# A change to a kernel

A Trainium2 kernel in Tile for eight cores. Each change is traced through the code before it is run; then its result is given, and at the end why.

## The inputs

From the reference program:

~~~python
D_MODEL = 1024
BATCH = 1
SEQ = 1024
DEPTH = 1
MIX_WIDTH = D_MODEL
HEAD_DIM = 64
NSA_HEADS = 8
NSA_KV_GROUPS = 2
HEADS_PER_GROUP = NSA_HEADS // NSA_KV_GROUPS
NSA_WIDTH = NSA_HEADS * HEAD_DIM
KV_WIDTH = NSA_KV_GROUPS * HEAD_DIM
CONV_WIDTH = MIX_WIDTH - NSA_WIDTH
CONV_GROUPS = CONV_WIDTH // HEAD_DIM
CONV_K = 3
CMP_STRIDE = 16
CMP_BLOCK = 2 * CMP_STRIDE
CMP_HIDDEN = 128
SLC_BLOCK = 64
SLC_TOPK = 8
WINDOW = 256
Q_BLOCK = 64
FORCE_BONUS = 1.0e4
N_BUCKETS = 32
MAX_DISTANCE = 128
MEM_HEADS = 4
MEM_HEAD_DIM = 64
MEM_WIDTH = MEM_HEADS * MEM_HEAD_DIM
MEM_LEN = 256
FFN_HIDDEN = -(-8 * D_MODEL // (3 * 256)) * 256
RMS_EPS = 1e-6
NEG_INF = -1e30
IN_SIZES = (NSA_WIDTH,) + (KV_WIDTH,) * 6 + (3 * NSA_HEADS,) + (CONV_WIDTH,) * 3
IN_WIDTH = sum(IN_SIZES)
IN_SPLITS = tuple(int(s) for s in np.cumsum(IN_SIZES)[:-1])
kernel_name = "hymba_nsa_shortconv_hybrid"
_drawn_inputs = setup_float32
def setup_float32(seed: int = 0) -> dict:
    key = jax.random.key(0)
    ks = jax.random.split(key, 24)
    f32 = jnp.float32
    nrm = lambda k, shape, fan_in: jax.random.normal(k, shape, f32) * fan_in ** -0.5
    gain = lambda k, shape: 1.0 + 0.05 * jax.random.normal(k, shape, f32)
    return {
        "x": jax.random.normal(ks[0], (BATCH, SEQ, D_MODEL), f32),
        "mem": jax.random.normal(ks[1], (BATCH, MEM_LEN, D_MODEL), f32),
        "rel_bias": 0.3 * jax.random.normal(ks[2], (NSA_HEADS, N_BUCKETS), f32),
        "norms": gain(ks[3], (DEPTH, 6, D_MODEL)),
        "mem_norm": gain(ks[4], (DEPTH, D_MODEL)),
        "gn_nsa": gain(ks[5], (DEPTH, NSA_WIDTH)),
        "gn_conv": gain(ks[6], (DEPTH, CONV_WIDTH)),
        "w_in": nrm(ks[7], (DEPTH, D_MODEL, IN_WIDTH), D_MODEL),
        "w_out": nrm(ks[8], (DEPTH, MIX_WIDTH, D_MODEL), MIX_WIDTH),
        "cmp_pe": 0.1 * jax.random.normal(ks[9], (DEPTH, CMP_BLOCK, HEAD_DIM), f32),
        "cmp_k_w1": nrm(ks[10], (DEPTH, CMP_BLOCK * HEAD_DIM, CMP_HIDDEN), CMP_BLOCK * HEAD_DIM),
        "cmp_k_w2": nrm(ks[11], (DEPTH, CMP_HIDDEN, HEAD_DIM), CMP_HIDDEN),
        "cmp_v_w1": nrm(ks[12], (DEPTH, CMP_BLOCK * HEAD_DIM, CMP_HIDDEN), CMP_BLOCK * HEAD_DIM),
        "cmp_v_w2": nrm(ks[13], (DEPTH, CMP_HIDDEN, HEAD_DIM), CMP_HIDDEN),
        "conv_w": nrm(ks[14], (DEPTH, CONV_K, CONV_WIDTH), CONV_K),
        "mem_wq": nrm(ks[15], (DEPTH, D_MODEL, MEM_WIDTH), D_MODEL),
        "mem_wkv": nrm(ks[16], (DEPTH, D_MODEL, 2 * MEM_WIDTH), D_MODEL),
        "mem_wo": nrm(ks[17], (DEPTH, MEM_WIDTH, D_MODEL), MEM_WIDTH),
        "ffn_wg": nrm(ks[18], (DEPTH, D_MODEL, FFN_HIDDEN), D_MODEL),
        "ffn_wu": nrm(ks[19], (DEPTH, D_MODEL, FFN_HIDDEN), D_MODEL),
        "ffn_wd": nrm(ks[20], (DEPTH, FFN_HIDDEN, D_MODEL), FFN_HIDDEN),
    }
def setup_float32(seed=0):
    import zlib
    import numpy as np
    out = dict(_drawn_inputs(seed))
    spreads = {}
    factors = {}
    for name, (base, spread) in spreads.items():
        noise = np.random.default_rng([zlib.crc32(name.encode()), seed]).standard_normal(out[name].shape)
        drawn = base * np.exp(spread * noise) if base else spread * noise
        out[name] = __import__('jax').numpy.asarray(drawn.astype(out[name].dtype))
    for name, factor in factors.items():
        out[name] = (out[name] * factor).astype(out[name].dtype)
    return out
def setup_inputs():
    return {k: jnp.asarray(v).astype(jnp.bfloat16) for k, v in setup_float32(0).items()}
~~~

## The kernel

This version passes the check below. Parts that the changes do not touch are left out, as marked.

~~~python
import math
import numpy as np
import ml_dtypes
import concourse.bass as bass
from concourse import mybir
BF = mybir.dt.bfloat16
F32 = mybir.dt.float32
ACT = mybir.ActivationFunctionType
ALU = mybir.AluOpType
AX = mybir.AxisListType
NEG = -1e30
NB16 = ml_dtypes.bfloat16
BOFF = 1040
BLEN = 2048
def input_shard_spec():
    return {}
def _bucket(dist):
    n = np.maximum(dist, 0)
    nf = np.maximum(n, 1).astype(np.float32)
    large = 16 + (np.log(nf / np.float32(16)) / np.float32(math.log(128 / 16)) * np.float32(16)).astype(np.int32)
    large = np.minimum(large, 31)
    return np.where(n < 16, n, large)
def _tables():
    ident = np.eye(128, dtype=np.float32)
# ... lines 25 to 37 left out
    tab = np.zeros((8, 128, 40), np.float32)
# ... lines 39 to 41 left out
    for pid in range(8):
# ... lines 43 to 64 left out
def kernel(tc, ins, outs):
    nc = tc.nc
    from contextlib import ExitStack
    es = ExitStack()
    E = mybir.EngineType
    with es:
        with tc.manual_schedule(engines={E.PE, E.Activation, E.DVE, E.SP, E.Pool}):
            _body(tc, nc, ins, outs, es)
def _body(tc, nc, ins, outs, es):
# ... lines 74 to 82 left out
    d_ind = nc.inline_tensor(ind_np.astype(NB16), name="t_ind")
    pid = nc.partition_id()
    V, S, G, T, SY = nc.vector, nc.scalar, nc.gpsimd, nc.tensor, nc.sync
    cst = es.enter_context(tc.sbuf_pool(name="cst", bufs=1))
    wk = es.enter_context(tc.sbuf_pool(name="wk", bufs=2))
    wp = es.enter_context(tc.sbuf_pool(name="wp", bufs=12))
    ps_ctx = tc.psum_pool(name="ps", bufs=2)
    ps = ps_ctx.__enter__()
    dr = es.enter_context(tc.tile_pool(name="dr", bufs=1, space=bass.MemoryType.DRAM))
    def s1(name):
        return ps.tile([128, 512], F32, name=name, tag="s1")
    def s2(name):
        return ps.tile([128, 1024], F32, name=name, tag="s2")
    def so(name):
        return ps.tile([128, 512], F32, name=name, tag="o")
    def sT(name):
        return ps.tile([128, 1024], BF, name=name, tag="s1")
    SYNC = mybir.DependencyInfo(mybir.DependencyClass.Sync, mybir.DependencyReason.DATA)
    def after(a, b):
        tc.add_manual_dep(a.ins, b.ins.name, SYNC, reason="order")
    wq_list = []
    def wdma(out, in_, lag=3):
        d = SY.dma_start(out=out, in_=in_)
        if len(wq_list) >= lag:
            after(d, wq_list[-lag])
        wq_list.append(d)
        return d
    def ct(name, shape, dt=BF, tag=None):
        return cst.tile(shape, dt, name=name, tag=tag or name)
# ... lines 112 to 114 left out
    ident = cpk[:, 0:128]
# ... lines 116 to 118 left out
    tab = cpk[:, 400:480].bitcast(F32)
    oh = ct("oh", [33, BLEN], tag="biasP")
    S.dma_start(out=oh[:], in_=d_oh[:, :])
    colsA = ct("colsA", [48, 128])
    S.dma_start(out=colsA[:], in_=ins["norms"][0].rearrange("r (k p) -> (r k) p", p=128))
    SY.dma_start(out=xm[:], in_=x[bass.ds(pid * 128, 128), :])
    mine0 = ct("mine0", [128, 2, 2, 128], tag="mine0")
    for v, nm in enumerate(("cmp_k_w1", "cmp_v_w1")):
        SY.dma_start(out=mine0[:, v], in_=ins[nm][0, bass.ds(pid * 256, 256), :].rearrange("(c p) h -> p c h", p=128))
    SY.dma_start(out=cpk[:], in_=d_pack[bass.ds(pid, 1), :, :].rearrange("a p c -> (a p) c"))
    xh = ct("xh", [18, 1024], tag="C")
    S.dma_start(out=xh[0:2, :], in_=x[bass.ds((pid * 128 + 1022) % 1024, 2), :])
    S.dma_start(out=xh[2:18, :], in_=x[bass.ds((pid * 128 + 128) % 1024, 16), :])
    S.preload_act_table_set("natural_log_exp_and_others")
    rbT = ct("rbT", [33, 8])
    G.memset(rbT[32:33, :], 1.0)
    G.dma_start(out=rbT[0:32, :], in_=ins["rel_bias"].rearrange("h b -> b h"), allow_slow_non_contiguous=True)
    colsB = ct("colsB", [48, 128])
    G.memset(colsB[:], 0.0)
    G.dma_start(out=colsB[28:44, :], in_=ins["cmp_pe"][0].rearrange("(c r) d -> c (r d)", r=2))
    w_in = ins["w_in"][0].rearrange("(k p) c -> p k c", p=128)
    def wt(shape, name):
        return wp.tile(shape, BF, name=name, tag="w")
    wkvh = []
    for hk in range(2):
        t = wt([128, 4, 792], "wkv%d" % hk)
        wdma(t[:], w_in[:, hk * 4:hk * 4 + 4, 512:1304])
        wkvh.append(t)
    cw1 = wt([128, 8, 512], "cw1")
    every1 = ct("every1", [128, 15, 512], tag="ev")
    every2 = ct("every2", [64, 8, 32])
    every3 = ct("everym", [128, 8, 128])
    cc_ctx = tc.collective(replica_groups=[list(range(8))], shared_outs=[cw1[:], every1[:, 7:15, :], every2[:], every3[:]], sems=4)
    cc = cc_ctx.__enter__()
    cc.remote_dma_broadcast_einops(cw1[:], mine0.rearrange("p v c h -> p (v c h)"), remote_sem=cc.sems[3], repeat="R p f -> S p R f")
    G.dma_start(out=colsB[0:8, :], in_=ins["mem_norm"][0].rearrange("(k p) -> k p", p=128))
    G.dma_start(out=colsB[8:12, :], in_=ins["gn_nsa"][0].rearrange("(k p) -> k p", p=128))
    G.dma_start(out=colsB[12:16, :], in_=ins["gn_conv"][0].rearrange("(k p) -> k p", p=128))
    G.dma_start(out=colsB[16:28, :], in_=ins["conv_w"][0].rearrange("r (k p) -> (r k) p", p=128))
    cw2 = ct("cw2", [128, 2, 64])
    G.dma_start(out=cw2[:, 0, :], in_=ins["cmp_k_w2"][0])
    G.dma_start(out=cw2[:, 1, :], in_=ins["cmp_v_w2"][0])
    mrow = ct("mrow", [32, 1024], tag="vsel")
    G.dma_start(out=mrow[:], in_=ins["mem"][0, bass.ds(pid * 32, 32), :])
    kaug = ct("kaug", [80, 2, 8, 128])
    for g in range(2):
        G.dma_start(out=kaug[64:80, g, :, :], in_=d_ind[:, :].rearrange("j (p k) -> j p k", p=8))
    G.memset(every1[:, 0:7, :].bitcast(mybir.dt.uint32), 0)
    rhsC = ct("rhsC", [128, 2, 128])
    wz = ct("wz", [128, 512])
    V.memset(wz[:], 0.0)
    def warm(ap, n):
        for _ in range(n):
            T.matmul(ap, lhsT=wz[:, 0:128], rhs=wz[:], start=True, stop=True, skip_group_check=True)
    eps = ct("eps", [128, 1], F32)
    V.memset(eps[:], 1e-6)
    ones = ct("ones", [128, 1])
    V.memset(ones[:], 1.0)
    pwz = so("pwz")
    warm(pwz[:], 10)
    kvP = ct("kvP", [128, 2, 3, 72])
    V.memset(kvP[:, :, 2, :], 0.0)
    junk = ct("junk", [128, 1024])
    junk2 = ct("junk2", [128, 512])
    def mean_sq(name, src, W, P=128):
        ss = ct(name, [128, 2], F32)
        H = src.shape[1] // 2
        S.activation(junk[0:P, 0:H], src[:, 0:H], ACT.Square, scale=1.0 / math.sqrt(W), accum_out=ss[0:P, 0:1])
        V.scalar_tensor_tensor(junk2[0:P, 0:H], src[:, H:2 * H], 1.0 / W, src[:, H:2 * H], ALU.mult, ALU.mult, accum_out=ss[0:P, 1:2])
        V.tensor_scalar(ss[0:P, 1:2], ss[0:P, 1:2], 1e-6, None, ALU.add)
        return ss
    def rs_of(name, ss, P=128, a=0):
        r = ct(name, [128, 1], F32)
        t = ct(name + "t", [128, 1], F32)
        S.activation(t[0:P], ss[0:P, a:a + 1], ACT.Ln, bias=ss[0:P, 1 - a:2 - a])
        S.activation(r[0:P], t[0:P], ACT.Exp, scale=-0.5)
        return r, t
    rx, _ = rs_of("rx", mean_sq("ssx", xm, 1024))
    xn = ct("xn", [128, 1024], tag="A")
    V.tensor_scalar(xn[:], xm[:], rx[:], None, ALU.mult)
    colsT = ct("colsT", [128, 96], F32)
    pcol = sT("pcol")
    T.transpose(pcol[:, 0:48], colsA[:], ident[0:48, 0:48])
    V.tensor_copy(colsT[:, 0:48], pcol[:, 0:48])
    rh, _ = rs_of("rh", mean_sq("ssh", xh[0:18, :], 1024, 18), 18)
    xT = ct("xT", [128, 8, 146])
# ... lines 205 to 218 left out
    def proj(ks):
        for k in ks:
            for i, (c, o) in enumerate(((256, 0), (512, 128), (384, 512), (640, 640))):
                wv = wkvh[k // 4][:, k % 4, c:c + 128]
                xv = xT[:, k, 2:130]
                T.matmul(pk[:, o:o + 128], lhsT=wv if i < 2 else xv, rhs=xv if i < 2 else wv,
                         start=(k == 0 and i % 2 == 0), stop=(k == 7), skip_group_check=True)
    def projc(ks):
        for k in ks:
            for v in range(2):
                for g in range(2):
                    for par in range(2):
                        c = v * 128 + g * 64
                        T.matmul(pcv[par * 64:par * 64 + 64, v, g, :], lhsT=wkvh[k // 4][:, k % 4, c:c + 64],
                                 rhs=xT[:, k, 2 + par:146:2], start=(k == 0 and v == 0 and g == 0), stop=(k == 7), skip_group_check=True)
    proj(range(4))
    pxh = sT("pxh")
    pxhv = pxh[:, 0:144].rearrange("p (k c) -> p k c", k=8)
    for k in range(8):
        T.transpose(pxhv[:, k, :], xhn[:, k * 128:(k + 1) * 128], ident[0:18, 0:18])
    V.tensor_tensor(xT[:, :, 0:2], pxhv[:, :, 0:2], g0.broadcast_to([128, 8, 2]), ALU.mult)
    V.tensor_tensor(xT[:, :, 130:146], pxhv[:, :, 2:18], g0.broadcast_to([128, 8, 16]), ALU.mult)
    bsb = ct("bsb", [8, BLEN], tag="H")
    for i in range(4):
        pb = so("pb%d" % i) if i % 2 == 0 else sT("pb%d" % i).bitcast(F32)
        T.matmul(pb[0:8, 0:512], lhsT=rbT[:], rhs=oh[:, i * 512:(i + 1) * 512], start=True, stop=True)
        S.copy(bsb[:, i * 512:(i + 1) * 512], pb[0:8, 0:512])
        if i == 0:
            projc(range(4))
    mine1 = ct("mine1", [128, 512])
    proj(range(4, 8))
    m1a = S.copy(mine1[:, 0:256], pk[:, 0:256])
    m1b = V.tensor_copy(mine1[:, 256:512], pk[:, 512:768])
    cc.remote_dma_broadcast_einops(every1[:, 7:15, :], mine1[:], remote_sem=cc.sems[0], repeat="R p f -> S p R f")
    projc(range(4, 8))
    V.tensor_copy(kvP[:, :, 0:2, :], pcv)
    pcolb = sT("pcolb")
    T.transpose(pcolb[:, 0:48], colsB[:], ident[0:48, 0:48])
    V.tensor_copy(colsT[:, 48:96], pcolb[:, 0:48])
    for v in range(2):
        V.tensor_copy(kvP[:, v, 2, 0:16], colsT[:, 76:92])
    wq = wt([128, 8, 512], "wq")
    for i in range(2):
        wdma(wq[:, 4 * i:4 * i + 4], w_in[:, 4 * i:4 * i + 4, 0:512], lag=2)
    dbias = dr.tile([8, BLEN], BF, name="dbias")
    SY.dma_start(out=dbias[:], in_=bsb[:])
    dfull = dbias[:, :]
    cmpb = ct("cmpb", [64, 8, 128])
    src = bass.AP(tensor=dfull.tensor, offset=dfull.offset + BOFF - 31 - 1008 + pid * 128, ap=[[16, 64], [BLEN, 8], [1, 128]])
    SY.dma_start(out=cmpb[:], in_=src)
    cc.wait_inc(cc.sems[3], 16, acquire=[cw1[:]])
    ph = so("ph")
    warm(ph[:], 4)
    phv = ph[:, 0:48].rearrange("p (v g n) -> p v g n", v=2, g=3)
    for v in range(2):
        for c in range(16):
            T.matmul(phv[:, v], lhsT=cw1[:, c // 2, v * 256 + (c % 2) * 128:v * 256 + (c % 2) * 128 + 128], rhs=kvP[:, v, :, c:c + 57:8], start=(c == 0), stop=(c == 15))
    cvb = ct("cvb", [128, 2], F32)
    V.tensor_copy(cvb[:].unsqueeze(2), phv[:, :, 2, 0:1])
    hh = ct("hh", [128, 2, 16], F32)
    V.tensor_tensor(hh.rearrange("p v (g n) -> p v g n", g=2), phv[:, :, 0:2, :],
                    cvb[:].unsqueeze(2).unsqueeze(3).broadcast_to([128, 2, 2, 8]), ALU.add)
    h2 = ct("h2", [128, 2, 16], F32)
    V.tensor_tensor(h2[:], hh[:], hh[:], ALU.mult)
    CU = 2.0 * math.sqrt(2.0 / math.pi)
    V.tensor_scalar(h2[:], h2[:], -0.044715 * CU, -CU, ALU.mult, ALU.add)
    V.tensor_tensor(h2[:], h2[:], hh[:], ALU.mult)
    V.tensor_scalar(h2[:], h2[:], 80.0, None, ALU.min)
    he = ct("he", [128, 2, 16], F32)
    S.activation(he[:], h2[:], ACT.Exp)
    V.tensor_scalar(he[:], he[:], 1.0, None, ALU.add)
    V.reciprocal(he[:], he[:])
    gTc = ct("gTc", [128, 2, 16])
    V.tensor_tensor(gTc[:], hh[:], he[:], ALU.mult)
    warm(pk[:, 0:512], 9)
    for v in range(2):
        T.matmul(ph[0:64, 64 + 16 * v:80 + 16 * v], lhsT=cw2[:, v, :], rhs=gTc[:, v, :], start=True, stop=True)
    mine2 = ct("mine2", [64, 32])
    m2 = V.tensor_copy(mine2[:], ph[0:64, 64:96])
    cc.remote_dma_broadcast_einops(every2[:], mine2[:], remote_sem=cc.sems[1], repeat="R p f -> S p R f")
    pg = so("pg")
    for k in range(8):
        T.matmul(pg[:, 0:24], lhsT=xT[:, k, 2:130], rhs=wkvh[k // 4][:, k % 4, 768:792], start=(k == 0), stop=(k == 7))
    gate = ct("gate", [128, 8, 3], F32)
    gatef = gate.rearrange("p h b -> p (h b)")
    V.tensor_scalar(gatef, pg[:, 0:24], -1.0, 80.0, ALU.mult, ALU.min)
    S.activation(gatef, gatef, ACT.Exp)
    V.tensor_scalar(gatef, gatef, 1.0, None, ALU.add)
    V.reciprocal(gatef, gatef)
    rm, _ = rs_of("rm", mean_sq("ssm", mrow[0:32, :], 1024, 32), 32)
    mn = ct("mn", [32, 1024], tag="acc")
    V.tensor_scalar(mn[:], mrow[:], rm[0:32], None, ALU.mult)
    pmT = sT("pmT")
    pmTv = pmT[:, 0:256].rearrange("p (k c) -> p k c", k=8)
    for k in range(8):
        T.transpose(pmTv[:, k, :], mn[:, k * 128:(k + 1) * 128], ident[0:32, 0:32])
    memT = ct("memT", [128, 8, 32])
    V.tensor_tensor(memT[:], pmTv, colsT[:, 48:56].unsqueeze(2).broadcast_to([128, 8, 32]), ALU.mult)
    biasP = ct("biasP", [128, 8, 256], tag="biasP")
    src = bass.AP(tensor=dfull.tensor, offset=dfull.offset + BOFF - 127, ap=[[1, 128], [BLEN, 8], [1, 256]])
    d = SY.dma_start(out=biasP[:], in_=src)
    after(d, m2)
    wcv = w_in[:, :, 1304:2840].rearrange("p k (j c) -> p k j c", j=3)
    wconv = [wt([128, 8, 512], "wc%d" % i) for i in range(3)]
    for mh in range(2):
        for i in range(3):
            wdma(wconv[i][:, :, mh * 256:mh * 256 + 256], wcv[:, :, i, mh * 256:mh * 256 + 256])
# ... lines 326 to 341 left out
    for i, r in enumerate((1, 3, 5)):
        gb.append(ct("gb%d" % i, [128, 1024]))
        wdma(gb[i][:], ins["norms"][0, r:r + 1, :].broadcast_to([128, 1024]))
    wgd = ins["ffn_wg"][0].rearrange("(k p) c -> p k c", p=128)
    wud = ins["ffn_wu"][0].rearrange("(k p) c -> p k c", p=128)
# ... lines 347 to 349 left out
    def load_gu(b):
        n = 512 if b < 5 else 256
        tg = wt([128, 8, n], "wg%d" % b)
        for j in range(2):
            wdma(tg[:, 4 * j:4 * j + 4], wgd[:, 4 * j:4 * j + 4, b * 512:b * 512 + n])
        tu = wt([128, 8, n], "wu%d" % b)
        for j in range(2):
            wdma(tu[:, 4 * j:4 * j + 4], wud[:, 4 * j:4 * j + 4, b * 512:b * 512 + n])
        gts.append(tg)
        uts.append(tu)
    def load_d(b):
        nt = 4 if b < 5 else 2
        td = wt([128, nt, 1024], "wd%d" % b)
        for j in range(nt // 2):
            wdma(td[:, 2 * j:2 * j + 2], wdd[:, b * 4 + 2 * j:b * 4 + 2 * j + 2, :])
        dts.append(td)
    qaug = ct("qaug", [80, 8, 128], tag="qaug")
    pq = so("pq")
    warm(pq[:], 3)
    for k in range(8):
        for m in range(4):
            T.matmul(pq[:, m * 128:(m + 1) * 128], lhsT=wq[:, k, m * 128:(m + 1) * 128], rhs=xT[:, k, 2:130],
                     start=(k == 0 and m == 0), stop=(k == 7), skip_group_check=True)
    kwin = ct("kwin", [64, 2, 3, 128])
    vwin = ct("vwin", [128, 3, 128])
    vsel = ct("vsel", [128, 8, 128])
    cc.wait_inc(cc.sems[0], 16, acquire=[every1[:, 7:15, :]])
    for g in range(2):
        V.tensor_copy(kwin[:, g], every1[g * 64:g * 64 + 64, bass.ds(pid + 5, 3), 128:256])
    V.tensor_copy(vwin[:], every1[:, bass.ds(pid + 5, 3), 384:512])
    for g in range(2):
        V.tensor_copy(kaug[0:64, g], every1[g * 64:g * 64 + 64, bass.ds(pid, 8), 0:128])
    G.memset(rhsC[:], 0.0)
    G.tensor_copy(vsel[:], every1[:, bass.ds(pid, 8), 256:384])
    pqv = pq.rearrange("p (m q) -> p m q", m=4)
    V.tensor_scalar(biasP[:, :, 128:256], biasP[:, :, 128:256], tab[:, 33:34], None, ALU.add)
    V.tensor_scalar(qaug[0:64, 0:8:2, :], pqv[0:64], 0.125, None, ALU.mult)
    S.mul(qaug[0:64, 1:8:2, :], pqv[64:128], 0.125)
    pcm = so("pcm")
    pcmv = pcm.rearrange("p (h n) -> p h n", h=8)
    for h in range(8):
        T.matmul(pcmv[:, h, :], lhsT=cmpb[:, h, :], rhs=jflip[0:64, 64:128], start=(h == 0), stop=False, skip_group_check=True)
    cc.wait_inc(cc.sems[1], 16, acquire=[every2[:]])
    kvc = ct("kvc", [64, 2, 2, 64])
    V.tensor_copy(kvc.rearrange("p v g (r n) -> p (v g) r n", r=8),
                  every2[:].rearrange("p r (c n) -> p c r n", n=8))
    for h in range(8):
        T.matmul(pcmv[:, h, :], lhsT=qaug[0:64, h, :], rhs=kvc[:, 0, h // 4, :], start=False, stop=True, skip_group_check=True)
    mc = ct("mc", [128, 8], F32)
    ec = ct("ec", [128, 8, 64], F32)
    G4 = [slice(0, 4), slice(4, 8)]
    V.tensor_reduce(mc[:], pcmv, axis=AX.X, op=ALU.max)
    for hs in G4:
        V.tensor_tensor(ec[:, hs], pcmv[:, hs], mc[:, hs].unsqueeze(2).broadcast_to([128, 4, 64]), ALU.subtract)
        S.activation(ec[:, hs], ec[:, hs], ACT.Exp)
    negw = ct("negw", [128, 8], F32)
    sw = ct("sw", [128, 8], F32)
    pws, pew, ptw = {}, {}, {}
    po_w = None
    def winA(hp):
        pw = s2("pw%d" % hp)
        pws[hp] = pw.rearrange("p (a k) -> p a k", a=2)
        for a in range(2):
            h = hp * 2 + a
            T.matmul(pws[hp][:, a, 0:384], lhsT=qaug[0:64, h, :], rhs=kwin[:, h // 4].rearrange("p a k -> p (a k)"), start=True, stop=False, skip_group_check=True)
            T.matmul(pws[hp][:, a, 0:128], lhsT=wmask[:], rhs=ident[:], start=False, stop=False, skip_group_check=True)
            T.matmul(pws[hp][:, a, 128:256], lhsT=biasP[:, h, 128:256], rhs=jflip[:], start=False, stop=False, skip_group_check=True)
            T.matmul(pws[hp][:, a, 256:384], lhsT=biasP[:, h, 0:128], rhs=jflip[:], start=False, stop=True, skip_group_check=True)
    def winM(hp):
        V.tensor_reduce(negw[:, 2 * hp:2 * hp + 2], pws[hp][:, :, 0:384], axis=AX.X, op=ALU.max, negate=True)
        pe = wk.tile([128, 8, 128], BF, name="pexp", bufs=2)
        pew[hp] = pe
        for a in range(2):
            h = hp * 2 + a
            S.activation(pe[:, 3 * a:3 * a + 3, :], pws[hp][:, a, 0:384].rearrange("p (t k) -> p t k", t=3), ACT.Exp, bias=negw[:, h:h + 1], accum_out=sw[:, h:h + 1])
    def winT(hp, eng):
        pt = sT("ptp%d" % hp)
        for i in range(6):
            T.transpose(pt[:, i * 128:(i + 1) * 128], pew[hp][:, i, :], ident[:])
        st = wk.tile([128, 8, 128], BF, name="pts", bufs=3)
        ptw[hp] = st
        v = pt[:, 0:768].rearrange("p (t q) -> p t q", t=6)
        if eng == "v":
            V.tensor_copy(st[:, 0:6, :], v)
        else:
            S.copy(st[:, 0:6, :], v)
    def winV(hp):
        for a in range(2):
            h = hp * 2 + a
            g = h // 4
            for p in range(3):
                T.matmul(po_w[:, h * 64:(h + 1) * 64], lhsT=ptw[hp][:, 3 * a + p, :], rhs=vwin[:, p, g * 64:(g + 1) * 64],
                         start=(h == 0 and p == 0), stop=(p == 2), skip_group_check=True)
    winA(0)
    winM(0)
    sc = ct("sc", [128, 8], F32)
    pcb = ct("pcb", [128, 8, 64])
    for hs in G4:
        V.tensor_reduce(sc[:, hs], ec[:, hs], axis=AX.X, op=ALU.add)
    V.tensor_scalar(sc[:], sc[:], 1e-30, None, ALU.max)
    V.reciprocal(sc[:], sc[:])
    V.tensor_scalar(sc[:], sc[:], tab[:, 32:33], None, ALU.mult)
    for hs in G4:
        V.tensor_tensor(pcb[:, hs], ec[:, hs], sc[:, hs].unsqueeze(2).broadcast_to([128, 4, 64]), ALU.mult)
    pcbv = pcb.rearrange("p (m a) n -> p m (a n)", m=4)
    pT = ct("pT", [128, 4, 128])
    pim = so("pim")
    warm(pim[:], 4)
    for g in range(2):
        pct = sT("pct%d" % g)
        for i in range(2):
            T.transpose(pct[:, i * 128:(i + 1) * 128], pcbv[:, 2 * g + i, :], ident[:])
        V.tensor_copy(pT[:, 2 * g:2 * g + 2, :], pct[:, 0:256].rearrange("p (m q) -> p m q", m=2))
    for m in range(4):
        T.matmul(pim[:, (m // 2) * 16:(m // 2) * 16 + 16], lhsT=pT[:, m, :], rhs=ovr[:], start=(m == 0), stop=(m % 2 == 1), skip_group_check=True)
    winA(1)
    score = ct("score", [128, 2, 16], F32)
    V.tensor_tensor(score[:], pim[:, 0:32].rearrange("p (g j) -> p g j", g=2), tab[:, 0:16].unsqueeze(1).broadcast_to([128, 2, 16]), ALU.add)
    m8 = ct("m8", [128, 2, 8], F32)
    rep = ct("rep", [128, 2, 16], F32)
    mkb = ct("mkb", [128, 2, 16])
    for g in range(2):
        V.max(m8[:, g], score[:, g])
    for g in range(2):
        V.match_replace(rep[:, g], m8[:, g], score[:, g], 3e30)
    V.tensor_scalar(rep[:], rep[:], 1e30, NEG, ALU.is_lt, ALU.mult)
    V.tensor_tensor(mkb[:], rep[:], tab[:, 16:32].unsqueeze(1).broadcast_to([128, 2, 16]), ALU.add)
    for g in range(2):
        pmk = so("pmk%d" % g) if g == 0 else sT("pmk1").bitcast(F32)
        T.matmul(pmk[64:80, 0:128], lhsT=mkb[:, g], rhs=ident[:], start=True, stop=True)
        (V.tensor_copy if g == 0 else S.copy)(qaug[64:80, 4 * g:4 * g + 4, :], pmk[64:80, 0:128].unsqueeze(1).broadcast_to([16, 4, 128]))
    negs = ct("negs", [128, 8], F32)
    ssl = ct("ssl", [128, 8], F32)
    pss_, pes, pts = {}, {}, {}
    def selA(h):
        g = h // 4
        pS = s2("pS%d" % h)
        pss_[h] = pS
        for c in range(2):
            T.matmul(pS[:, c * 512:(c + 1) * 512], lhsT=qaug[:, h, :], rhs=kaug[:, g, c * 4:c * 4 + 4, :].rearrange("p a k -> p (a k)"),
                     start=True, stop=(c == 0), skip_group_check=True)
        T.matmul(pS[:, 768:896], lhsT=biasP[:, h, 128:256], rhs=jflip[:], start=False, stop=False, skip_group_check=True)
        T.matmul(pS[:, 896:1024], lhsT=biasP[:, h, 0:128], rhs=jflip[:], start=False, stop=True, skip_group_check=True)
    def selM(h):
        V.tensor_reduce(negs[:, h:h + 1], pss_[h][:], axis=AX.X, op=ALU.max, negate=True)
        pe = wk.tile([128, 8, 128], BF, name="pexp", bufs=2)
        pes[h] = pe
        S.activation(pe[:], pss_[h].rearrange("p (t k) -> p t k", t=8), ACT.Exp, bias=negs[:, h:h + 1], accum_out=ssl[:, h:h + 1])
    def selT(h):
        pt = sT("pts%d" % h)
        for i in range(8):
            T.transpose(pt[:, i * 128:(i + 1) * 128], pes[h][:, i, :], ident[:])
        st = wk.tile([128, 8, 128], BF, name="pts", bufs=3)
        pts[h] = st
        v = pt.rearrange("p (t q) -> p t q", t=8)
        if h in (2, 5):
            S.copy(st[:], v)
        else:
            V.tensor_copy(st[:], v)
    def selV(h, po, first):
        g = h // 4
        for p in range(8):
            T.matmul(po[:, h * 64:(h + 1) * 64], lhsT=pts[h][:, p, :], rhs=vsel[:, p, g * 64:(g + 1) * 64],
                     start=(first and p == 0), stop=(p == 7), skip_group_check=True)
    ogT = ct("ogT", [128, 4, 128])
    sqc = ct("sqc", [128, 4, 128], tag="mine0")
    pvs, ys = {}, {}
    def convc(m, j):
        if j == 0:
            pvs[m] = so("pv%d" % m)
        pv = pvs[m]
        for k in range(8):
            T.matmul(pv[:, j * 130:(j + 1) * 130], lhsT=wconv[j][:, k, m * 128:(m + 1) * 128], rhs=xT[:, k, 0:130], start=(k == 0), stop=(k == 7))
        if j < 2:
            return
        cv = wk.tile([128, 3, 130], F32, name="cv")
        S.copy(cv[:], pv[:, 0:390].rearrange("p (j c) -> p j c", j=3))
        u = wk.tile([128, 130], F32, name="u")
        G.tensor_tensor(u[:], cv[:, 1], cv[:, 2], ALU.mult)
        y = wk.tile([128, 128], F32, name="y", bufs=4)
        y2 = wk.tile([128, 128], F32, name="y2")
        G.tensor_scalar(y[:], u[:, 2:130], colsT[:, 64 + m:65 + m], None, ALU.mult)
        G.tensor_scalar(y2[:], u[:, 1:129], colsT[:, 68 + m:69 + m], None, ALU.mult)
        G.tensor_tensor(y[:], y[:], y2[:], ALU.add)
        G.tensor_scalar(y2[:], u[:, 0:128], colsT[:, 72 + m:73 + m], None, ALU.mult)
        G.tensor_tensor(y[:], y[:], y2[:], ALU.add)
        G.tensor_tensor(y[:], y[:], cv[:, 0, 2:130], ALU.mult)
        ys[m] = y
    def conv_end(m):
        S.activation(sqc[:, m, :], ys[m][:], ACT.Square)
        S.activation(ogT[:, m, :], ys[m][:], ACT.Copy, scale=colsT[:, 60 + m:61 + m])
    accb = ct("accb", [128, 8, 64])
    acc = ct("acc", [128, 8, 64], F32)
    tc_ = ct("tcmp", [128, 8, 64], F32)
    def rsum(name, s, hs, br):
        r = ct(name, [128, 8], F32)
        V.tensor_scalar(r[:, hs], s[:, hs], 1e-30, None, ALU.max)
        V.reciprocal(r[:, hs], r[:, hs])
        V.tensor_tensor(r[:, hs], r[:, hs], gate[:, hs, br], ALU.mult)
        return r[:, hs].unsqueeze(2)
# ... lines 550 to 553 left out
    ft = ct("ft", [128, 8, 64], F32, tag="ec")
    mine3 = ct("mine3", [128, 128])
    def f_win():
        rw = rsum("rw", sw, A8, 2)
        V.tensor_tensor(acc[:], po_w.rearrange("p (h d) -> p h d", h=8), rw.broadcast_to([128, 8, 64]), ALU.mult)
    def f_poc1():
        pvt = sT("pvt")
        for g in range(2):
            T.transpose(pvt[:, g * 64:(g + 1) * 64], vdup[:, g].rearrange("p a n -> p (a n)"), ident[0:64, 0:64])
        pvt2 = pvt[:, 0:128].rearrange("p (g d) -> p g d", g=2)
        V.tensor_copy(rhsC[0:64, :, 0:64], pvt2[0:64])
        V.tensor_copy(rhsC[64:128, :, 64:128], pvt2[64:128])
    def f_poc2():
        poc = so("poc")
        for m in range(4):
            T.matmul(poc[:, m * 128:(m + 1) * 128], lhsT=pT[:, m, :], rhs=rhsC[:, m // 2, :], start=True, stop=True)
        V.tensor_tensor(tc_[:], poc.rearrange("p (h d) -> p h d", h=8), gate[:, :, 0:1].broadcast_to([128, 8, 64]), ALU.mult)
        G.tensor_tensor(acc[:], acc[:], tc_[:], ALU.add)
    def f_mem():
        pkm = so("pkm")
        for m in range(4):
            for k in range(8):
                T.matmul(pkm[:, m * 32:(m + 1) * 32], lhsT=wmkv[:, k, m * 128:(m + 1) * 128], rhs=memT[:, k, :], start=(k == 0), stop=(k == 7))
        V.tensor_copy(mine3[:], pkm[:, 0:128])
        cc.remote_dma_broadcast_einops(every3[:], mine3[:], remote_sem=cc.sems[2], repeat="R p f -> S p R f")
    def fold_sel(g):
        hs = G4[g]
        rs_ = rsum("rs%d" % g, ssl, hs, 1)
        V.tensor_tensor(ft[:, hs], pos[g].rearrange("p (h d) -> p h d", h=8)[:, hs], rs_.broadcast_to([128, 4, 64]), ALU.mult)
    items = [("w", i) for i in range(4)] + [("s", i) for i in range(8)]
    def doA(it):
        if it[0] == "w":
            winA(it[1])
        else:
            selA(it[1])
    def doM(it):
        if it[0] == "w":
            winM(it[1])
        else:
            selM(it[1])
    def doT(it):
        if it[0] == "w":
            winT(it[1], "v")
        else:
            selT(it[1])
    def doV(it):
        if it[0] == "w":
            winV(it[1])
        else:
            g = it[1] // 4
            if g not in pos:
                pos[g] = so("po_s%d" % g)
            selV(it[1], pos[g], it[1] % 4 == 0)
    def fill(i):
        if i in (0, 1, 2, 3, 4, 5):
            for q in (2 * i, 2 * i + 1):
                convc(q // 3, q % 3)
        if i == 4:
            f_win()
        if i == 6:
            f_poc1()
        if i == 7:
            f_poc2()
        if i == 8:
            f_mem()
        if i == 9:
            fold_sel(0)
            V.tensor_tensor(accb[:, G4[0]], acc[:, G4[0]], ft[:, G4[0]], ALU.add)
    winM(1)
    for i in range(12):
        if i == 1:
            po_w = so("po_w")
        doT(items[i])
        if i + 2 < 12:
            doA(items[i + 2])
            doM(items[i + 2])
        if i >= 1:
            doV(items[i - 1])
        fill(i)
        if 6 <= i <= 9:
            conv_end(i - 6)
    G.tensor_tensor(wmq, wmq, colsT[:, 16:24].unsqueeze(2).broadcast_to([128, 8, 256]), ALU.mult)
    pss = so("pss")
    for m in range(4):
        T.matmul(pss[:, 0:1], lhsT=sqc[:, m, :], rhs=ones[:], start=(m == 0), stop=(m == 3))
    rcv = ct("rcv", [128, 1], F32)
    S.activation(rcv[:], pss[:, 0:1], ACT.Ln, bias=eps[:], scale=1.0 / 512)
    S.activation(rcv[:], rcv[:], ACT.Exp, scale=-0.5)
    hconv = ct("hconv", [128, 1024])
    phc = s2("phc")
    for c in range(2):
# ... lines 645 to 647 left out
        if c == 0:
            doV(items[11])
            fold_sel(1)
            V.tensor_tensor(accb[:, G4[1]], acc[:, G4[1]], ft[:, G4[1]], ALU.add)
    pot = sT("pot")
    potv = pot[:, 0:512].rearrange("p (m q) -> p m q", m=4)
    oT = ct("oT", [128, 4, 128])
    accf = accb.rearrange("p h d -> p (h d)")
    ssn = ct("ssn", [128, 1], F32)
    for m in range(4):
        T.transpose(potv[:, m, :], accf[:, m * 128:(m + 1) * 128], ident[:])
    V.tensor_tensor(oT[:], potv, colsT[:, 56:60].unsqueeze(2).broadcast_to([128, 4, 128]), ALU.mult)
    S.activation(junk[:, 0:512], accf, ACT.Square, scale=1.0 / math.sqrt(512.0), accum_out=ssn[:])
    V.tensor_scalar(ssn[:], ssn[:], 1e-6, None, ALU.add)
    rinv = ct("rinv", [128, 1], F32)
    S.activation(rinv[:], ssn[:], ACT.Ln)
    S.activation(rinv[:], rinv[:], ACT.Exp, scale=0.5)
    hc2 = ct("hc2", [128, 1024], tag="tcmp")
    H0, H1 = slice(0, 512), slice(512, 1024)
# ... lines 667 to 672 left out
    wzp = pz.tile([128, 512], F32, name="wzp")
    def bk(name, dt=F32):
        return pb8.tile([128, 512 if dt == F32 else 1024], dt, name=name, tag="b")
    ph1 = [bk("ph1a"), bk("ph1b")]
    for c in range(2):
        cs = slice(c * 512, (c + 1) * 512)
        for m in range(4):
            T.matmul(ph1[c][:], lhsT=oT[:, m, :], rhs=wo2[0][:, m, cs], start=(m == 0), stop=False)
        T.matmul(ph1[c][:], lhsT=ident[:], rhs=hc2[:, cs], start=False, stop=True)
    def resid(name, pp, gbt, eps_ap, xi, xo):
        ss = ct(name + "ss", [128, 2], F32)
        S.activation(junk[:, H0], pp[0][:], ACT.Square, scale=1.0 / 32, accum_out=ss[:, 0:1])
        V.tensor_scalar(ss[:, 0:1], ss[:, 0:1], eps_ap, None, ALU.add)
        S.activation(junk[:, H1], pp[1][:], ACT.Square, scale=1.0 / 32, accum_out=ss[:, 1:2])
        rr = ct(name + "rr", [128, 1], F32)
        S.activation(rr[:], ss[:, 1:2], ACT.Ln, bias=ss[:, 0:1])
        S.activation(rr[:], rr[:], ACT.Exp, scale=-0.5)
        tt = ct(name + "tt", [128, 1024], tag="restmp")
        sc1 = ct(name + "sc", [128, 512], tag="ressc")
        V.scalar_tensor_tensor(tt[:, H0], pp[0][:], rr[:], gbt[:, H0], ALU.mult, ALU.mult)
        S.activation(sc1[:], pp[1][:], ACT.Copy, scale=rr[:])
        V.tensor_tensor(xo[:, H0], xi[:, H0], tt[:, H0], ALU.add)
        V.tensor_tensor(tt[:, H1], sc1[:], gbt[:, H1], ALU.mult)
        V.tensor_tensor(xo[:, H1], xi[:, H1], tt[:, H1], ALU.add)
        return tt
    x1 = ct("x1", [128, 1024])
    tt1 = resid("r1", ph1, gb[0], epsn[:], xm, x1)
    px1 = [bk("px1a"), bk("px1b")]
    for k in range(8):
        T.matmul(px1[k // 4][:, (k % 4) * 128:(k % 4) * 128 + 128], lhsT=xm[:, k * 128:(k + 1) * 128], rhs=ident[:], start=(k % 4 == 0), stop=False, skip_group_check=True)
    cc.wait_inc(cc.sems[2], 16, acquire=[every3[:]])
    cc_ctx.__exit__(None, None, None)
    pvm = bk("pvm", BF)
    pvmv = pvm[:, 0:512].rearrange("p (i o d) -> p i o d", i=2, o=2)
    vTc = ct("vTc", [128, 2, 256])
    G.tensor_copy(vTc.rearrange("p o (r c) -> p o r c", r=8), every3[:, :, 64:128].rearrange("p r (o c) -> p o r c", o=2))
    for i in range(2):
        for o in range(2):
            T.transpose(pvmv[:, i, o, :], vTc[:, o, i * 128:(i + 1) * 128], ident[:])
    vm = ct("vm", [128, 2, 2, 128])
    kmT = ct("kmT", [128, 2, 256])
    G.tensor_copy(kmT.rearrange("p o (r c) -> p o r c", r=8), every3[:, :, 0:64].rearrange("p r (o c) -> p o r c", o=2))
    warm(wzp[:], 7)
    for k in range(8):
        T.matmul(px1[k // 4][:, (k % 4) * 128:(k % 4) * 128 + 128], lhsT=tt1[:, k * 128:(k + 1) * 128], rhs=ident[:], start=False, stop=True, skip_group_check=True)
    x1T = ct("x1T", [128, 8, 128], tag="A")
    S.copy(x1T[:, 0:4], px1[0].rearrange("p (k q) -> p k q", k=4))
    V.tensor_copy(x1T[:, 4:8], px1[1].rearrange("p (k q) -> p k q", k=4))
    warm(wzp[:], 2)
    pqm = bk("pqm")
    for k in range(8):
        for m in range(2):
            T.matmul(pqm[:, m * 128:(m + 1) * 128], lhsT=wmq[:, k, m * 128:(m + 1) * 128], rhs=x1T[:, k, :],
                     start=(k == 0 and m == 0), stop=(k == 7), skip_group_check=True)
    ssx1 = ct("ssx1", [128, 2], F32)
    S.activation(junk[:, H0], x1[:, H0], ACT.Square, scale=1.0 / 32, accum_out=ssx1[:, 0:1])
    V.scalar_tensor_tensor(junk2[:], x1[:, H1], 1.0 / 1024, x1[:, H1], ALU.mult, ALU.mult, accum_out=ssx1[:, 1:2])
    V.tensor_scalar(ssx1[:, 1:2], ssx1[:, 1:2], 1e-6, None, ALU.add)
    qmT = ct("qmT", [128, 2, 128])
    r2, _ = rs_of("r2", ssx1)
    S.copy(qmT[:], pqm[:, 0:256].rearrange("p (m q) -> p m q", m=2))
    r2s = ct("r2s", [128, 1], F32)
    V.tensor_scalar(r2s[:], r2[:], 0.125, None, ALU.mult)
    S.copy(vm[:], pvmv)
    pSm = [bk("pSm0"), bk("pSm1")]
    for b in range(2):
        for o in range(2):
            T.matmul(pSm[b][:, o * 256:o * 256 + 256], lhsT=qmT[b * 64:b * 64 + 64, o, :], rhs=kmT[b * 64:b * 64 + 64, o, :], start=True, stop=True)
    warm(wzp[:], 5)
    pm_ = ct("pm_", [128, 4, 256], tag="qaug")
    smm = ct("smm", [128, 4], F32)
    ptm = ct("ptm", [128, 8, 128], tag="vsel")
    nms = [ct("negm%d" % b, [128, 2], F32) for b in range(2)]
    for b in range(2):
        V.tensor_reduce(nms[b][:], pSm[b].rearrange("p (o k) -> p o k", o=2), axis=AX.X, op=ALU.max, negate=True)
        V.tensor_scalar(nms[b][:], nms[b][:], r2s[:], None, ALU.mult)
        for o in range(2):
            a = b * 2 + o
            S.activation(pm_[:, a, :], pSm[b][:, o * 256:o * 256 + 256], ACT.Exp, bias=nms[b][:, o:o + 1], scale=r2s[:], accum_out=smm[:, a:a + 1])
    for b in range(2):
        ptp = bk("ptm_p%d" % b, BF)
        for o in range(2):
            for i in range(2):
                t = o * 2 + i
                T.transpose(ptp[:, t * 128:(t + 1) * 128], pm_[:, b * 2 + o, i * 128:(i + 1) * 128], ident[:])
        V.tensor_copy(ptm[:, 4 * b:4 * b + 4], ptp[:, 0:512].rearrange("p (t q) -> p t q", t=4))
        if b == 0:
            warm(wzp[:], 2)
    V.reciprocal(smm[:], smm[:])
    pom = bk("pom")
    for a in range(4):
# ... lines 764 to 790 left out
    r3, _ = rs_of("r3", ss2, 128, 1)
# ... lines 792 to 807 left out
    for b in range(NBt):
# ... lines 809 to 815 left out
        sg = wk.tile([128, 512], BF, name="sg")
# ... lines 817 to 837 left out
    SY.dma_start(out=ov[:, 0:4, :], in_=ev[:, 0:4, :])
    S.dma_start(out=ov[:, 4:8, :], in_=ev[:, 4:8, :])
~~~

## The check

Each version is built for the chip and then run in the instruction-level simulator with its race detector on. The run must end, and the outputs must be finite and agree with the reference within bounds. A version can fail by a data race, a semaphore race, a deadlock, NaN or inf, wrong values, a read of memory that it has not written, or a refusal by the build. The simulator fills memory that was never written with NaN and refuses most reads of bytes that still belong to an earlier tile. Tile gives a tile its slot at its first write; tiles of one tag take their slots in the order in which the code first writes them, while other ready work may be reordered; a deadlock over slots is found when the kernel is built. The race detector takes semaphore waits and drains, with what follows from them, as order. Queue order serves between TensorE's matmuls and transposes, except in the row-tile case below; on another engine it does not order a compute instruction's write after an earlier compute instruction's read, whatever the distance. It also counts as data races, when nothing orders them, two engines on one PSUM bank and 32-partition quadrant, reads included; two matmuls from different row tiles of one tiling mode into one bank and quadrant; and two Pool instructions in which different Q7 cores both read or both write the same 16 partitions, the cores being counted from each operand's start partition. A wait on an engine's compute instruction covers its earlier compute instructions. Most reads of SBUF or PSUM bytes last written under another tensor's name are refused, padding included.

## Change 1, to the kernel above

~~~diff
--- before.py
+++ after.py
@@ -161,10 +161,9 @@
     mrow = ct("mrow", [32, 1024], tag="vsel")
     G.dma_start(out=mrow[:], in_=ins["mem"][0, bass.ds(pid * 32, 32), :])
     kaug = ct("kaug", [80, 2, 8, 128])
-    for g in range(2):
-        G.dma_start(out=kaug[64:80, g, :, :], in_=d_ind[:, :].rearrange("j (p k) -> j p k", p=8))
-    G.memset(every1[:, 0:7, :].bitcast(mybir.dt.uint32), 0)
+    V.memset(every1[:, 0:7, :].bitcast(mybir.dt.uint32), 0)
     rhsC = ct("rhsC", [128, 2, 128])
+    V.memset(rhsC[:], 0.0)
     wz = ct("wz", [128, 512])
     V.memset(wz[:], 0.0)
     def warm(ap, n):
@@ -260,6 +259,8 @@
     wq = wt([128, 8, 512], "wq")
     for i in range(2):
         wdma(wq[:, 4 * i:4 * i + 4], w_in[:, 4 * i:4 * i + 4, 0:512], lag=2)
+    for g in range(2):
+        SY.dma_start(out=kaug[64:80, g, :, :], in_=d_ind[:, :].rearrange("j (p k) -> j p k", p=8))
     dbias = dr.tile([8, BLEN], BF, name="dbias")
     SY.dma_start(out=dbias[:], in_=bsb[:])
     dfull = dbias[:, :]
@@ -296,24 +297,6 @@
     mine2 = ct("mine2", [64, 32])
     m2 = V.tensor_copy(mine2[:], ph[0:64, 64:96])
     cc.remote_dma_broadcast_einops(every2[:], mine2[:], remote_sem=cc.sems[1], repeat="R p f -> S p R f")
-    pg = so("pg")
-    for k in range(8):
-        T.matmul(pg[:, 0:24], lhsT=xT[:, k, 2:130], rhs=wkvh[k // 4][:, k % 4, 768:792], start=(k == 0), stop=(k == 7))
-    gate = ct("gate", [128, 8, 3], F32)
-    gatef = gate.rearrange("p h b -> p (h b)")
-    V.tensor_scalar(gatef, pg[:, 0:24], -1.0, 80.0, ALU.mult, ALU.min)
-    S.activation(gatef, gatef, ACT.Exp)
-    V.tensor_scalar(gatef, gatef, 1.0, None, ALU.add)
-    V.reciprocal(gatef, gatef)
-    rm, _ = rs_of("rm", mean_sq("ssm", mrow[0:32, :], 1024, 32), 32)
-    mn = ct("mn", [32, 1024], tag="acc")
-    V.tensor_scalar(mn[:], mrow[:], rm[0:32], None, ALU.mult)
-    pmT = sT("pmT")
-    pmTv = pmT[:, 0:256].rearrange("p (k c) -> p k c", k=8)
-    for k in range(8):
-        T.transpose(pmTv[:, k, :], mn[:, k * 128:(k + 1) * 128], ident[0:32, 0:32])
-    memT = ct("memT", [128, 8, 32])
-    V.tensor_tensor(memT[:], pmTv, colsT[:, 48:56].unsqueeze(2).broadcast_to([128, 8, 32]), ALU.mult)
     biasP = ct("biasP", [128, 8, 256], tag="biasP")
     src = bass.AP(tensor=dfull.tensor, offset=dfull.offset + BOFF - 127, ap=[[1, 128], [BLEN, 8], [1, 256]])
     d = SY.dma_start(out=biasP[:], in_=src)
@@ -373,18 +356,18 @@
     kwin = ct("kwin", [64, 2, 3, 128])
     vwin = ct("vwin", [128, 3, 128])
     vsel = ct("vsel", [128, 8, 128])
+    pqv = pq.rearrange("p (m q) -> p m q", m=4)
+    V.tensor_scalar(qaug[0:64, 0:8:2, :], pqv[0:64], 0.125, None, ALU.mult)
+    S.mul(qaug[0:64, 1:8:2, :], pqv[64:128], 0.125)
+    pg = so("pg")
+    for k in range(8):
+        T.matmul(pg[:, 0:24], lhsT=xT[:, k, 2:130], rhs=wkvh[k // 4][:, k % 4, 768:792], start=(k == 0), stop=(k == 7))
+    rm, _ = rs_of("rm", mean_sq("ssm", mrow[0:32, :], 1024, 32), 32)
+    mn = ct("mn", [32, 1024], tag="acc")
+    V.tensor_scalar(mn[:], mrow[:], rm[0:32], None, ALU.mult)
     cc.wait_inc(cc.sems[0], 16, acquire=[every1[:, 7:15, :]])
     for g in range(2):
         V.tensor_copy(kwin[:, g], every1[g * 64:g * 64 + 64, bass.ds(pid + 5, 3), 128:256])
-    V.tensor_copy(vwin[:], every1[:, bass.ds(pid + 5, 3), 384:512])
-    for g in range(2):
-        V.tensor_copy(kaug[0:64, g], every1[g * 64:g * 64 + 64, bass.ds(pid, 8), 0:128])
-    G.memset(rhsC[:], 0.0)
-    G.tensor_copy(vsel[:], every1[:, bass.ds(pid, 8), 256:384])
-    pqv = pq.rearrange("p (m q) -> p m q", m=4)
-    V.tensor_scalar(biasP[:, :, 128:256], biasP[:, :, 128:256], tab[:, 33:34], None, ALU.add)
-    V.tensor_scalar(qaug[0:64, 0:8:2, :], pqv[0:64], 0.125, None, ALU.mult)
-    S.mul(qaug[0:64, 1:8:2, :], pqv[64:128], 0.125)
     pcm = so("pcm")
     pcmv = pcm.rearrange("p (h n) -> p h n", h=8)
     for h in range(8):
@@ -395,6 +378,7 @@
                   every2[:].rearrange("p r (c n) -> p c r n", n=8))
     for h in range(8):
         T.matmul(pcmv[:, h, :], lhsT=qaug[0:64, h, :], rhs=kvc[:, 0, h // 4, :], start=False, stop=True, skip_group_check=True)
+    V.tensor_scalar(biasP[:, :, 128:256], biasP[:, :, 128:256], tab[:, 33:34], None, ALU.add)
     mc = ct("mc", [128, 8], F32)
     ec = ct("ec", [128, 8, 64], F32)
     G4 = [slice(0, 4), slice(4, 8)]
@@ -416,7 +400,11 @@
             T.matmul(pws[hp][:, a, 128:256], lhsT=biasP[:, h, 128:256], rhs=jflip[:], start=False, stop=False, skip_group_check=True)
             T.matmul(pws[hp][:, a, 256:384], lhsT=biasP[:, h, 0:128], rhs=jflip[:], start=False, stop=True, skip_group_check=True)
     def winM(hp):
+        winR(hp)
+        winE(hp)
+    def winR(hp):
         V.tensor_reduce(negw[:, 2 * hp:2 * hp + 2], pws[hp][:, :, 0:384], axis=AX.X, op=ALU.max, negate=True)
+    def winE(hp):
         pe = wk.tile([128, 8, 128], BF, name="pexp", bufs=2)
         pew[hp] = pe
         for a in range(2):
@@ -441,6 +429,12 @@
                 T.matmul(po_w[:, h * 64:(h + 1) * 64], lhsT=ptw[hp][:, 3 * a + p, :], rhs=vwin[:, p, g * 64:(g + 1) * 64],
                          start=(h == 0 and p == 0), stop=(p == 2), skip_group_check=True)
     winA(0)
+    pmT = sT("pmT")
+    pmTv = pmT[:, 0:256].rearrange("p (k c) -> p k c", k=8)
+    for k in range(8):
+        T.transpose(pmTv[:, k, :], mn[:, k * 128:(k + 1) * 128], ident[0:32, 0:32])
+    memT = ct("memT", [128, 8, 32])
+    V.tensor_tensor(memT[:], pmTv, colsT[:, 48:56].unsqueeze(2).broadcast_to([128, 8, 32]), ALU.mult)
     winM(0)
     sc = ct("sc", [128, 8], F32)
     pcb = ct("pcb", [128, 8, 64])
@@ -474,6 +468,8 @@
         V.match_replace(rep[:, g], m8[:, g], score[:, g], 3e30)
     V.tensor_scalar(rep[:], rep[:], 1e30, NEG, ALU.is_lt, ALU.mult)
     V.tensor_tensor(mkb[:], rep[:], tab[:, 16:32].unsqueeze(1).broadcast_to([128, 2, 16]), ALU.add)
+    V.tensor_copy(vwin[:], every1[:, bass.ds(pid + 5, 3), 384:512])
+    G.tensor_copy(vsel[:], every1[:, bass.ds(pid, 8), 256:384])
     for g in range(2):
         pmk = so("pmk%d" % g) if g == 0 else sT("pmk1").bitcast(F32)
         T.matmul(pmk[64:80, 0:128], lhsT=mkb[:, g], rhs=ident[:], start=True, stop=True)
@@ -490,8 +486,9 @@
                      start=True, stop=(c == 0), skip_group_check=True)
         T.matmul(pS[:, 768:896], lhsT=biasP[:, h, 128:256], rhs=jflip[:], start=False, stop=False, skip_group_check=True)
         T.matmul(pS[:, 896:1024], lhsT=biasP[:, h, 0:128], rhs=jflip[:], start=False, stop=True, skip_group_check=True)
-    def selM(h):
+    def selR(h):
         V.tensor_reduce(negs[:, h:h + 1], pss_[h][:], axis=AX.X, op=ALU.max, negate=True)
+    def selE(h):
         pe = wk.tile([128, 8, 128], BF, name="pexp", bufs=2)
         pes[h] = pe
         S.activation(pe[:], pss_[h].rearrange("p (t k) -> p t k", t=8), ACT.Exp, bias=negs[:, h:h + 1], accum_out=ssl[:, h:h + 1])
@@ -586,11 +583,10 @@
             winA(it[1])
         else:
             selA(it[1])
-    def doM(it):
-        if it[0] == "w":
-            winM(it[1])
-        else:
-            selM(it[1])
+    def doR(it):
+        (winR if it[0] == "w" else selR)(it[1])
+    def doE(it):
+        (winE if it[0] == "w" else selE)(it[1])
     def doT(it):
         if it[0] == "w":
             winT(it[1], "v")
@@ -605,33 +601,49 @@
                 pos[g] = so("po_s%d" % g)
             selV(it[1], pos[g], it[1] % 4 == 0)
     def fill(i):
-        if i in (0, 1, 2, 3, 4, 5):
-            for q in (2 * i, 2 * i + 1):
-                convc(q // 3, q % 3)
+        if i < 8:
+            m = i // 2
+            if i % 2 == 0:
+                convc(m, 0)
+                convc(m, 1)
+            else:
+                convc(m, 2)
         if i == 4:
             f_win()
         if i == 6:
             f_poc1()
-        if i == 7:
+        if i == 8:
             f_poc2()
-        if i == 8:
+        if i == 9:
             f_mem()
-        if i == 9:
-            fold_sel(0)
-            V.tensor_tensor(accb[:, G4[0]], acc[:, G4[0]], ft[:, G4[0]], ALU.add)
-    winM(1)
+    for g in range(2):
+        V.tensor_copy(kaug[0:64, g], every1[g * 64:g * 64 + 64, bass.ds(pid, 8), 0:128])
+    gate = ct("gate", [128, 8, 3], F32)
+    gatef = gate.rearrange("p h b -> p (h b)")
+    V.tensor_scalar(gatef, pg[:, 0:24], -1.0, 80.0, ALU.mult, ALU.min)
+    S.activation(gatef, gatef, ACT.Exp)
+    V.tensor_scalar(gatef, gatef, 1.0, None, ALU.add)
+    V.reciprocal(gatef, gatef)
+    winR(1)
+    winE(1)
     for i in range(12):
         if i == 1:
             po_w = so("po_w")
         doT(items[i])
         if i + 2 < 12:
             doA(items[i + 2])
-            doM(items[i + 2])
+            doR(items[i + 2])
         if i >= 1:
             doV(items[i - 1])
         fill(i)
-        if 6 <= i <= 9:
-            conv_end(i - 6)
+        if i + 2 < 12:
+            doE(items[i + 2])
+        if i in (4, 6, 8, 10):
+            conv_end(i // 2 - 2)
+        if i == 8:
+            fold_sel(0)
+        if i == 11:
+            V.tensor_tensor(accb[:, G4[0]], acc[:, G4[0]], ft[:, G4[0]], ALU.add)
     G.tensor_tensor(wmq, wmq, colsT[:, 16:24].unsqueeze(2).broadcast_to([128, 8, 256]), ALU.mult)
     pss = so("pss")
     for m in range(4):
@@ -712,7 +724,7 @@
     vm = ct("vm", [128, 2, 2, 128])
     kmT = ct("kmT", [128, 2, 256])
     G.tensor_copy(kmT.rearrange("p o (r c) -> p o r c", r=8), every3[:, :, 0:64].rearrange("p r (o c) -> p o r c", o=2))
-    warm(wzp[:], 7)
+    warm(wzp[:], 5)
     for k in range(8):
         T.matmul(px1[k // 4][:, (k % 4) * 128:(k % 4) * 128 + 128], lhsT=tt1[:, k * 128:(k + 1) * 128], rhs=ident[:], start=False, stop=True, skip_group_check=True)
     x1T = ct("x1T", [128, 8, 128], tag="A")
@@ -730,7 +742,7 @@
     V.tensor_scalar(ssx1[:, 1:2], ssx1[:, 1:2], 1e-6, None, ALU.add)
     qmT = ct("qmT", [128, 2, 128])
     r2, _ = rs_of("r2", ssx1)
-    S.copy(qmT[:], pqm[:, 0:256].rearrange("p (m q) -> p m q", m=2))
+    V.tensor_copy(qmT[:], pqm[:, 0:256].rearrange("p (m q) -> p m q", m=2))
     r2s = ct("r2s", [128, 1], F32)
     V.tensor_scalar(r2s[:], r2[:], 0.125, None, ALU.mult)
     S.copy(vm[:], pvmv)
~~~

### Trace

1. The hunks in order.
 - Setup: the two `kaug[64:80]` loads leave the Pool queue. The clears of `every1[:, 0:7]` and `rhsC` become `V.memset`.
 - After the `wq` loads: the `kaug[64:80]` loads go on SY, ahead of `dbias`.
 - After `m2`: `pg`, `gate`, `rm`, `mn`, `pmT`, `memT` leave.
 - After `pq`: qaug writes, `pg` matmuls (tag "o"), `rm`, `mn` (tag "acc") come before the sems[0] wait; `vwin`, `kaug[0:64]`, `vsel` leave.
 - The `biasP` add moves behind the pcm matmuls.
 - `winM`/`selM` split into R (reduce) and E (exp).
 - `pmT` (tag "s1") and `memT` follow `winA(0)`; `vwin` and `vsel` follow `mkb`.
 - `fill` spreads convolution over trips 0 to 7, with f_poc2 at 8 and f_mem at 9. `kaug[0:64]` and `gate` precede `winR(1)`. conv_end, fold_sel(0) and the accb half move.
 - Tail: `warm(wzp[:], 5)`, and `qmT` copied by V.

2. Do the moved clears still come first? `every1[:, 0:7]` has 7·512 bf16 per partition, a whole number of uint32 words. The collective owns rows 7:15, disjoint from the clear. `kwin` reads `bass.ds(pid + 5, 3)`: rows 5 to 7 for pid 0, 12 to 14 for pid 7. It follows both the memset and `cc.wait_inc(cc.sems[0], 16, acquire=[every1[:, 7:15, :]])`. `vwin` and `vsel` stay behind that acquire. The RAW from V's memset to V's or Pool's read is a tile dependency, for which Tile generates a wait. `rhsC` is cleared whole, then f_poc1 overwrites two blocks on V, also tracked. Closed.

3. `kaug`: who writes all 80 partitions before `selA`? SY writes 64:80 for both g; V writes 0:64 for both g before the loop. The first `selA` is at i=2 (`items[4]` = ("s",0)). The DMA has equal dtypes and no accumulate, so the SY queue is legal. It needs nothing that comes later on SY. The two writers touch disjoint partitions. Closed.

4. Does the late read of `pg` jam tag "o" (2 slots)? The first writes run ph, pq, pg, pcm, pim, pmk0, pv0. pg needs ph's slot, whose last read is `m2`. pcm needs pq's, read by V and S in the qaug writes now standing earlier. pg is held until `V.tensor_scalar(gatef, pg[:, 0:24]...)`, behind score and mkb on V. pim must therefore take pcm's slot, released by the `ec` subtractions, which precede it and need no pim.
 Would strict rotation instead make pim wait for pg? Then score on V would wait for pim while pg's read sat behind score, a cycle. The former loop decides the point: there po_w was written at i=1 and held to f_win at i=4, while pv1 (i=1) and pv2 (i=3) both passed through the other slot. Rotation would have put pv2 onto po_w's slot and blocked TensorE ahead of winV(3). So whichever slot is free is given, and pim gets pcm's. pmk0 then gets pim's after score. pg is released before the loop. No cycle.

5. Tag "o" in the loop.
 - i=0: pv0. i=1: po_w takes the other slot in `doV(items[0])`; convc(0,2) finishes pv0 and S copies it out.
 - i=2: pv1 takes pv0's slot; it is copied at i=3.
 - i=4: doV(items[3]) ends po_w; pv2 takes pv1's slot; f_win releases po_w.
 - i=5: pos[0] takes po_w's slot; pv2 is finished and copied.
 - i=6: pv3, copied at i=7. i=8: doV(items[7]) completes heads 0 to 3; poc takes pv3's slot; fold_sel(0) frees pos[0].
 - i=9: pos[1] and pkm take the two free slots. After i=11: pss takes pkm's.
 At most two are live at any point, and every releasing read depends only on earlier TensorE work. Closed.

6. Does delaying E after `doV` and `fill` lock s2 or `pexp`? At trip i, `doA(items[i + 2])` needs the s2 slot of item i, whose E ran in trip i-2, or before the loop for items 0 and 1. `pexp` (bufs=2) for item i+2 needs doT(i), which starts the same trip. `pts` (bufs=3) at doT(i) needs doV(i-3), run in trip i-2. At i=9, doE(items[11]) is the last; at i=10 and 11 both guards skip. R writes `negw`/`negs` before E reads them. Closed.

7. "s1": pmT is written after winA(0), read by `memT` on V, then pct0, pct1, pmk1 follow. V reaches memT having waited only on its transposes and `mn`. Two slots suffice.

8. Shared cst tags. "acc": `mn` is read by the pmT transposes, long before f_win first writes the whole of `acc`. "vsel": `mrow` is read by mean_sq and the `mn` scaling, both before the `vsel` copy, for which Tile inserts release waits. "biasP": the add still precedes winA(0), its first reader. "ec": `ft` first appears at i=8, after pcb has read `ec`. Closed.

9. Tag "w": wkv0 and wkv1 are now held until pg, after pq. pq waits for the `wq` loads, issued early on SY, and pg for `m2`. `after(d, m2)` holds the biasP load, but m2 needs only earlier work. Some later loads are left out, yet nothing printed before pg waits on them. No cycle seen.

10. Values. Convolution: even trips run j=0,1 and odd trips j=2, m=0 to 3, all twelve calls. conv_end at 4, 6, 8, 10 gives m=0 to 3; y (bufs=4) holds all four, computed at trips 1, 3, 5, 7. `acc`: f_win at 4, the Pool add in f_poc2 at 8, accb half 0 at 11 and half 1 later; both read after the add. `ft` half 0 is complete at 8, with ssl for heads 0 to 3 from trips 2 to 5. `gate` is final before f_win. f_mem reads memT, ready before the loop.

11. Engine rules. V may read PSUM, so `qmT` from pqm is legal with one tensor input; the Trainium skill's ban is on two PSUM inputs. V and S read pq on partitions 0:64 and 64:128, which are different quadrants. Pool touches no PSUM in the moved lines: `vsel` reads and writes SBUF on all 128 partitions. Fewer `warm(wzp)` matmuls change only scratch.

12. Weighing: no hunk leaves a reader before its writer, and no slot cycle survives the count. The riskiest access is gate's late read of pg across pim and pmk0; it closes because the pcm slot is freed by the `ec` subtractions and free slots are reused out of rotation, as po_w's long hold shows. Left-out loads leave a small doubt. The forecast is a pass.

Verdict before the run: it passes the check (chance of passing: 86 in 100).

### Result

The version passed the check.

## Why change 1 passed

A near version deadlocked:

~~~text
concourse.bass_interp.DeadlockException: Deadlock detected!
Tile pkm_1085 (needed by I-1086, InstMatmult from kernel.py::573) is waiting for a slot of tag 'o' of pool 'ps' (bufs=2); all of that tag's slots are held by po_s0_894, po_s1_1076.
Tile wg4_1468 (needed by I-1469, InstDMACopy from kernel.py::105) is waiting for a slot of tag 'w' of pool 'wp' (bufs=12); all of that tag's slots are held by wg0_1444, wg1_1450, wg2_1456, wg3_1462, wmkv_444, wmqo_453, wout0_450, wout1_447, wu0_1447, wu1_1453, wu2_1459, wu3_1465.
If the tiles on a line above must be live at the same time, raise bufs= for their tag or give some of them another tag.
[cut]
~~~

From that version to this one:

~~~diff
--- before.py
+++ after.py
@@ -641,6 +641,7 @@
         if i in (4, 6, 8, 10):
             conv_end(i // 2 - 2)
-        if i == 10:
+        if i == 8:
             fold_sel(0)
+        if i == 11:
             V.tensor_tensor(accb[:, G4[0]], acc[:, G4[0]], ft[:, G4[0]], ALU.add)
     G.tensor_tensor(wmq, wmq, colsT[:, 16:24].unsqueeze(2).broadcast_to([128, 8, 256]), ALU.mult)
~~~

The easiest place to break is tag "o" of pool `ps`, which has two slots, at trip i=9. `po_s0` is first written at i=5, in `doV(items[4])`. It is complete at i=8, when `doV(items[7])` adds head 3. At i=9 `doV(items[8])` writes `po_s1` first, then `f_mem` needs a slot for `pkm`.

The lines `if i == 8:` and `fold_sel(0)` put the last read of `po_s0` ahead of both. `poc`, the other tile at i=8, is read by the `tc_` product in `f_poc2`. Both slots are therefore released by work that stands before `po_s1` and `pkm`.

The near version folded at i=10. Its message says that `pkm` waits for tag 'o' while `po_s0` and `po_s1` hold it. `po_s1` still needs heads 5 to 7. The fold that frees `po_s0` stands on VectorE behind `V.tensor_copy(mine3[:], pkm[:, 0:128])`, which needs `pkm`: a cycle. That ordering is read from the code; the message names the waiting tile, the matmul that needs it and the holders. The `wg4` line is likely a consequence, since `wmkv` is held for the blocked `pkm` matmuls.

The deciding rule, a slot given at first write and deadlock found at build, comes from the check's text; the message shows a matmul as the instruction that needs the slot. Moving the `accb` add to i=11 is not what frees the slot.

On a chip. No chip run of this version is shown, and a pass in the simulator leaves that open.

The trace in hindsight. The forecast was right. Step 5 decided it: "fold_sel(0) frees pos[0]" at i=8, then `pos[1]` and `pkm` at i=9. Step 12 ranked `pg` as the riskiest access, while the near run broke at `pkm`.

Step 5 is false in "every releasing read depends only on earlier TensorE work": `fold_sel(0)` also needs `ssl`, accumulated by ScalarE, and `gate`. Both are produced earlier.

Step 7 is false in "waited only on its transposes and `mn`": ahead of `memT` on VectorE stand the `kvc` copy, which needs the sems[1] count, and the `mc` and `ec` reads of `pcm`. None needs a later "s1" tile.

The pass settles the doubt about `pg` held across `pim` and `pmk0`. It also settles step 9's left-out loads for this build.

To carry over. When a pipelined loop's fold is moved under a two-slot PSUM tag, list the live accumulators trip by trip and check that the read freeing the old one stands, on its own engine, before any read of the new tile that needs its slot.
